# A change to a kernel

A Trainium2 kernel in raw Bass. Each change is traced through the code before it is run; then its result is given, and at the end why.

## The inputs

From the reference program:

~~~python
D_MODEL = 1024
BATCH = 1
SEQ = 1024
DEPTH = 2
DEC_BATCH = 8
DEC_SEQ = 16
PAST_LEN = 128
CHUNK = 64
Q_BLOCK = 128
N_MIXERS = 2
N_MLA = (DEPTH + 1) // 2
N_SB = DEPTH // 2
MLA_HEADS = 8
MLA_NOPE = 128
MLA_ROPE = 64
MLA_V = 128
MLA_Q_LORA = 512
MLA_KV_LORA = 256
MLA_IN = MLA_Q_LORA + MLA_KV_LORA + MLA_ROPE
ROPE_THETA = 10000.0
SB_HEADS = 16
SB_HEAD_DIM = 64
SB_WIDTH = SB_HEADS * SB_HEAD_DIM
D_FF = 4 * D_MODEL
EPS = 1e-6
kernel_name = 'hybrid_mla_stickbreaking_streaming_step'
_drawn_inputs = setup_inputs
def setup_inputs(seed: int = 0) -> dict:
    key = jax.random.key(seed)
    ks = jax.random.split(key, 24)
    f32 = jnp.float32
    def w(k, shape, fan_in):
        return jax.random.normal(k, shape, f32) * (fan_in ** -0.5)
    def gain(k, shape):
        return 1.0 + 0.1 * jax.random.normal(k, shape, f32)
    return {
        'x_prompt': jax.random.normal(ks[0], (BATCH, SEQ, D_MODEL), f32),
        'x_sample': jax.random.normal(ks[1], (DEC_BATCH, DEC_SEQ, D_MODEL), f32),
        'cache_mla_ckv': jax.random.normal(ks[2], (N_MLA, DEC_BATCH, PAST_LEN, MLA_KV_LORA), f32),
        'cache_mla_krope': jax.random.normal(ks[3], (N_MLA, DEC_BATCH, PAST_LEN, MLA_ROPE), f32),
        'cache_sb_k': jax.random.normal(ks[4], (N_SB, DEC_BATCH, PAST_LEN, SB_HEADS, SB_HEAD_DIM), f32),
        'cache_sb_v': jax.random.normal(ks[5], (N_SB, DEC_BATCH, PAST_LEN, SB_HEADS, SB_HEAD_DIM), f32),
        'norm_mix': gain(ks[6], (DEPTH, D_MODEL)),
        'norm_mlp': gain(ks[7], (DEPTH, D_MODEL)),
        'norm_final': gain(ks[8], (D_MODEL,)),
        'mla_w_in': w(ks[9], (N_MLA, D_MODEL, MLA_IN), D_MODEL),
        'mla_g_q': gain(ks[10], (N_MLA, MLA_Q_LORA)),
        'mla_w_qb': w(ks[11], (N_MLA, MLA_Q_LORA, MLA_HEADS * (MLA_NOPE + MLA_ROPE)), MLA_Q_LORA),
        'mla_g_kv': gain(ks[12], (N_MLA, MLA_KV_LORA)),
        'mla_w_kvb': w(ks[13], (N_MLA, MLA_KV_LORA, MLA_HEADS * (MLA_NOPE + MLA_V)), MLA_KV_LORA),
        'mla_w_o': w(ks[14], (N_MLA, MLA_HEADS * MLA_V, D_MODEL), MLA_HEADS * MLA_V),
        'sb_w_in': w(ks[15], (N_SB, D_MODEL, 3 * SB_WIDTH), D_MODEL),
        'sb_w_o': w(ks[16], (N_SB, SB_WIDTH, D_MODEL), SB_WIDTH),
        'mlp_w_up': w(ks[17], (DEPTH, D_MODEL, D_FF), D_MODEL),
        'mlp_w_down': w(ks[18], (DEPTH, D_FF, D_MODEL), D_FF),
    }
def setup_inputs(seed=0):
    import zlib
    import numpy as np
    out = dict(_drawn_inputs(seed))
    spreads = {}
    factors = {'mla_g_q': 3.319}
    for name, (base, spread) in spreads.items():
        noise = np.random.default_rng([zlib.crc32(name.encode()), seed]).standard_normal(out[name].shape)
        drawn = base * np.exp(spread * noise) if base else spread * noise
        out[name] = __import__('jax').numpy.asarray(drawn.astype(out[name].dtype))
    for name, factor in factors.items():
        out[name] = (out[name] * factor).astype(out[name].dtype)
    return out
~~~

## The kernel

This version passes the check below. Parts that the changes do not touch are left out, as marked.

~~~python
from contextlib import ExitStack
import numpy as np
import concourse.bass as bass
from concourse import mybir
F32 = mybir.dt.float32
F32R = mybir.dt.float32r
BF16 = mybir.dt.bfloat16
ACT = mybir.ActivationFunctionType
ALU = mybir.AluOpType
AX = mybir.AxisListType
P = 128
D_MODEL = 1024
# ... lines 13 to 16 left out
NT = NPT + 1
TOK = NT * P
HEADS, NOPE, ROPE, VDIM = 8, 128, 64, 128
Q_LORA, KV_LORA = 512, 256
QT, CT = Q_LORA // P, KV_LORA // P
# ... lines 22 to 26 left out
CHUNK = 64
MLA_SCALE = float((NOPE + ROPE) ** -0.5)
SB_SCALE = float(SB_DIM ** -0.5)
# ... lines 30 to 35 stand in the diff
    return ap.bitcast(F32)
def product(pe, out, w, m, start, stop, resumed=False):
    pe.matmul(out, w[0], m[0], start=start, stop=False, skip_group_check=resumed)
# ... lines 39 to 42 left out
class Signal:
    def __init__(self, nc, name, credit=0):
        self.sem, self.credit = nc.alloc_semaphore(name), credit
    def start(self, engine):
        engine.sem_inc(self.sem, self.credit)
# ... lines 48 to 53 stand in the diff
        x_in = [sb(f"a_x{u}", [P, D_MODEL]) for u in range(2)]
        square_junk = sb("a_junk", [P, D_MODEL])
        xn = sb("a_xn", [P, D_MODEL])
# ... lines 57 to 61 left out
        h_t = [[sb(f"a_h{u}{s}", [P, KT, P], F32R) for s in "hl"] for u in range(2)]
        w_in = sb("a_winh", [P, KT, MLA_IN], F32R)
        w_qr = sb("a_wqrh", [P, QT, HEADS * ROPE], F32R)
        with ExitStack() as before:
            w_in_raw = before.enter_context(nc.sbuf_tensor("a_winr", [P, KT, MLA_IN], F32))
            w_qr_raw = before.enter_context(nc.sbuf_tensor("a_wqrr", [P, QT, HEADS * ROPE], F32))
        w_in = [w_in, sb("a_winl", [P, KT, MLA_IN], F32R)]
        w_qr = [w_qr, sb("a_wqrl", [P, QT, HEADS * ROPE], F32R)]
# ... lines 70 to 74 left out
        qr = sb("a_qr", [P, HEADS * 2 * ROPE])
        qr_cos = sb("a_qrc", [P, HEADS * ROPE])
        qr_sin = sb("a_qrs", [P, HEADS * ROPE])
        qr_stack = [sb(f"a_qrst{u}", [P, HEADS, P], F32R) for u in range(2)]
# ... lines 79 to 82 left out
        bank = ctx.enter_context(nc.psum_tensor("a_ps", [P, 8, 512], F32))
        xt, a1, a2, cqt, ckt, qrp, qrt = (bank[:, 0:2, :], bank[:, 2, :], bank[:, 3, :], bank[:, 4, :],
                                          bank[:, 5, :], bank[:, 6, :], bank[:, 7, :])
# ... lines 86 to 99 stand in the diff
                 [(w_qr_raw[:, k, :], *(w[:, k, :] for w in w_qr)) for k in range(QT)]
        w_lo = [s["a_w_lo_pool"], s["a_w_lo_dve"]]
        x_rows = [io["x_prompt"][0, t * P:(t + 1) * P, :] for t in range(NPT)]
# ... lines 103 to 106 left out
        def _(sp):
            def load_x(t):
                if t >= 2:
                    sp.wait_ge(s["a_xn"], t - 1)
                sp.dma_start(x_in[t % 2][:], x_rows[t]).then_inc(s[f"a_x{t % 2}"], 16)
            def load_w(n):
                if n < KT:
                    dst, src = pieces[n][0], io["mla_w_in"][0, n * P:(n + 1) * P, :]
                else:
                    k = n - KT
                    src = io["mla_w_qb"][0, k * P:(k + 1) * P, :].rearrange(
                        "p (h c) -> p h c", h=HEADS)[:, :, NOPE:]
# ... lines 119 to 146 left out
            def store_q(t):
                sp.wait_ge(s["a_qrt_lo"], 2 * (t + 1))
# ... lines 149 to 162 left out
            sp.wait_ge(s["a_next_w"], 48)
        @block.scalar
        def _(act):
# ... lines 166 to 178 left out
            def latents_hi(t):
                act.wait_ge(s["a_cqt"], t + 1)
                act.copy(cqT[0][:, :, t * P:(t + 1) * P],
                         cqt.rearrange("p (k c) -> p k c", k=QT)).then_inc(s["a_cq_hi"], 1)
# ... lines 183 to 186 left out
            def q_rope_hi(t, b):
# ... lines 188 to 190 left out
                act.copy(qr_stack[t % 2][:, 4 * b:4 * b + 4, :], rotary_bank(t, b).rearrange(
                    "p (k c) -> p k c", k=4)).then_inc(s["a_qrt_hi"], 1)
            def weights_hi(n):
                act.wait_ge(w_arrived[n], 16)
                raw, hi, _ = pieces[n]
                act.copy(hi, raw).then_inc(s["a_w_hi"], 1)
# ... lines 197 to 205 left out
            for t in range(NT):
# ... lines 207 to 221 left out
                act.wait_ge(s["a_cq_sq"], t + 1)
                act.activation(square_junk[:, 0:KV_LORA], a2[:, 0:KV_LORA], ACT.Square,
# ... lines 224 to 229 stand in the diff
                    q_rope_hi(t, b)
        @block.gpsimd
        def _(pool):
# ... lines 233 to 241 left out
            def weights_rest(n):
                pool.wait_ge(s["a_w_hi"], n + 1)
                raw, hi, lo = pieces[n]
                pool.tensor_tensor(lo, raw, f32(hi), ALU.subtract).then_inc(w_lo[0], 1)
# ... lines 246 to 257 left out
        def _(dve):
            def normalise_x(t):
# ... lines 260 to 262 left out
                dve.scalar_tensor_tensor(out=xn[:], in0=x_in[t % 2][:], scalar=rs[:, t, 0:1],
                                         in1=gain_x[:], op0=ALU.mult, op1=ALU.mult).then_inc(s["a_xn"], 1)
            def h_lo(t):
                for b in range(2):
                    dve.wait_ge(s["a_h_hi"], 2 * t + b + 1)
                    dst = [h_t[t % 2][i][:, 4 * b:4 * b + 4, :] for i in range(2)]
                    dve.tensor_tensor(dst[1], xt[:, b, :].rearrange("p (k c) -> p k c", k=4),
                                      f32(dst[0]), ALU.subtract).then_inc(s["a_h_lo"], 1)
            def latents_lo(t):
                cols = slice(t * P, (t + 1) * P)
                dve.wait_ge(s["a_cq_hi"], t + 1)
                dve.tensor_tensor(cqT[1][:, :, cols], cqt.rearrange("p (k c) -> p k c", k=QT),
                                  f32(cqT[0][:, :, cols]), ALU.subtract).then_inc(s["a_cq_lo"], 1)
                dve.wait_ge(s["a_ck_hi"], 2 * (t + 1))
                dve.tensor_tensor(ckvT[1][:, :, cols], ckt[:, 0:CT * P].rearrange("p (k c) -> p k c", k=CT),
                                  f32(ckvT[0][:, :, cols]), ALU.subtract).then_inc(s["a_ck_lo"], 1)
                dve.tensor_tensor(krT[1][:, cols], ckt[:, CT * P:CT * P + P],
                                  f32(krT[0][:, cols]), ALU.subtract).then_inc(s["a_ck_lo"], 1)
# ... lines 281 to 294 left out
            def q_rope_lo(t, b):
                dve.wait_ge(s["a_qrt_hi"], 2 * t + b + 1)
                low = qr_stack[t % 2][ROPE:P, 4 * b:4 * b + 4, :]
                dve.tensor_tensor(low, rotary_bank(t, b)[ROPE:P, :].rearrange("p (k c) -> p k c", k=4),
                                  f32(low), ALU.subtract).then_inc(s["a_qrt_lo"], 1)
            def weights_rest(n):
                dve.wait_ge(s["a_w_hi"], n + 1)
                raw, hi, lo = pieces[n]
                dve.tensor_tensor(lo, raw, f32(hi), ALU.subtract).then_inc(w_lo[1], 1)
# ... lines 304 to 312 left out
            def rotate_queries(t):
                waits = [("a_qr", t + 1)]
                if t >= 1:
                    waits += [("a_qrot", t), ("a_qrt", 2 * t)]
                rotate(qr[:], (qr_cos[:], qr_sin[:]), queries_bank(t), HEADS, t, "a_qr_mul", "a_qrot", waits)
            for t in range(NT):
# ... lines 319 to 327 left out
                if t >= 2:
                    q_rope_lo(t - 2, 0)
# ... lines 330 to 335 left out
                dve.scalar_tensor_tensor(out=ckv[t % 2][:], in0=a2[:, 0:KV_LORA],
                                         scalar=rs[:, t, 2:3], in1=gain_kv[:],
                                         op0=ALU.mult, op1=ALU.mult).then_inc(s["a_ckv"], 1)
                waits = [("a_kr", t)] if t >= 1 else []
                rotate(kr[t % 2][:], (kr_cos[:], kr_sin[:]), a2[:, KV_LORA:KV_LORA + ROPE], 1, t,
# ... lines 341 to 354 stand in the diff
                pe.wait_ge(s["a_xn"], t + 1)
                for b in range(2):
                    if t >= 1:
                        pe.wait_ge(s["a_h_lo"], 2 * (t - 1) + b + 1)
                    for k in range(4):
                        last = pe.transpose(xt[:, b, k * P:(k + 1) * P],
                                            xn[:, (4 * b + k) * P:(4 * b + k + 1) * P], ident[:])
                    last.then_inc(s["a_xt"], 1)
            def transpose_latents(t):
# ... lines 364 to 366 left out
                for k in range(QT):
                    last = pe.transpose(cqt[:, k * P:(k + 1) * P], cq[:, k * P:(k + 1) * P], ident[:])
# ... lines 369 to 382 left out
            def transpose_rotary(t, b):
                pe.wait_ge(s["a_qrot"], t + 1)
                if rotary_bank(t, b) is qrt and 2 * t + b >= 1:
                    pe.wait_ge(s["a_qrt_lo"], 2 * t + b - (t == NT - 1))
                for k in range(4):
                    h = 4 * b + k
                    last = pe.transpose(rotary_bank(t, b)[:, k * P:(k + 1) * P], qr[:, h * P:(h + 1) * P], ident[:])
                last.then_inc(s["a_qrt"], 1)
            def project(t, out, c0, c1, done, emptied):
# ... lines 392 to 394 left out
                for k in range(KT):
                    if t == 0:
                        pe.wait_ge(w_lo[k % 2], k // 2 + 1)
                    last = product(pe, out[:, 0:c1 - c0], [h[:, k, :] for h in h_t[t % 2]],
                                   [w[:, k, c0:c1] for w in w_in], k == 0, k == KT - 1)
                last.then_inc(s[done], 1)
# ... lines 401 to 409 stand in the diff
                    transpose_latents(t - 1)
                project(t, a2, Q_LORA, MLA_IN, "a_a2", [("a_kr", t)] if t else [])
                if t >= 2:
                    transpose_rotary(t - 2, 1)
                if t == 1:
                    for w in w_lo:
                        pe.wait_ge(w, NW // 2)
# ... lines 417 to 427 stand in the diff
    first = P if keys == 640 else 0
    chunks, at = [], first
# ... lines 430 to 432 left out
        at = end
# ... lines 434 to 443 left out
def raw_weights(nc, ctx):
    return [ctx.enter_context(nc.sbuf_tensor(f"raw_{n}", shape, F32)) for n, shape in (
        ("wq", [P, QT, 2, NOPE]), ("wkv", [P, CT, 2, NOPE + VDIM]))]
def load_raw_weights(sp, io, raw, i, wq_in, wkv_in):
    for a in range(2):
        sp.dma_start(raw[0][:, :, a, :], io["mla_w_qb"][0].rearrange(
            "(k p) (h c) -> p k h c", p=P, h=HEADS)[:, :, 2 * i + a, 0:NOPE]).then_inc(wq_in, 16)
    sp.dma_start(raw[1][:].rearrange("p k a c -> p k (a c)"), io["mla_w_kvb"][0].rearrange(
        "(k p) n -> p k n", p=P)[:, :, bass.ds(i * 2 * (NOPE + VDIM), 2 * (NOPE + VDIM))]).then_inc(wkv_in, 16)
def mla_attention_stage(nc, io, scratch, raw, q_rope_out, o_out):
    PAIRS = HEADS // 2
    Q_TASKS, K_TASKS, V_TASKS = 2 * 3, 2 * 2, NPT // 2
    PROJ = Q_TASKS + K_TASKS + V_TASKS
    QK = Q_TASKS + K_TASKS
    WEIGHTS_AT = 6
    TAIL = {13: (0, 1), 14: (2, 3), 15: (4, 5, 6, 7), 16: (8, 9)}
    with nc.cleanup_on_exit(), ExitStack() as ctx:
        def sb(name, shape, dt=F32):
            return ctx.enter_context(nc.sbuf_tensor(name, shape, dt))
        wq_raw, wkv_raw = raw
        wq = [sb(f"b_wq{s}", [P, QT, 2, NOPE], F32R) for s in "hl"]
        wkv = [sb(f"b_wkv{s}", [P, CT, 2, NOPE + VDIM], F32R) for s in "hl"]
        qn = [sb(f"b_qn{s}", [P, 2, TOK], F32R) for s in "hl"]
        kn = [sb(f"b_kn{s}", [P, 2, SEQ], F32R) for s in "hl"]
        v = [sb(f"b_v{s}", [P, NPT, 2 * VDIM], F32R) for s in "hl"]
        qr = sb("b_qr", [P, 2, SEQ], F32R)
        prob = [sb(f"b_p{u}", [P, SEQ]) for u in range(3)]
        pt = [[sb(f"b_pt{u}{s}", [P, NPT, GQ], F32R) for s in "hl"] for u in range(2)]
# ... lines 472 to 474 left out
        w_four = sb("b_w_four", [P, CT, 4, NOPE + VDIM])
        w_two = raw[0][:].rearrange("p k a c -> p (k a c)").rearrange("p (k n) -> p k n", k=CT)
        bank = ctx.enter_context(nc.psum_tensor("b_ps", [P, 8, 512], F32))
# ... lines 478 to 482 left out
        w_hi, w_lo = signal("b_w_hi"), signal("b_w_lo")
# ... lines 484 to 504 left out
        def _(sp):
# ... lines 506 to 510 left out
            def store(i, g):
                o_done.wait(sp, i * GROUPS + g + 1)
                cols = slice((g % 4) * GQ, (g % 4 + 1) * GQ)
                sp.dma_start(scratch["oT"][2 * i + g // 4, :, cols], o_st[g % 2][:]).then_inc(
                    o_out[g % 2].sem, 16)
            for x in o_out:
                x.start(sp)
            sp.sem_inc(wq_in.sem, 32)
            sp.sem_inc(wkv_in.sem, 16)
            sp.wait_ge(q_rope_out[0].sem, 16 * ((NT + 1) // 2))
            sp.wait_ge(q_rope_out[1].sem, 16 * (NT // 2))
            load_rotary(0)
            w_lo.wait(sp, 2)
            load_weights(1)
            def body(i, more_weights, more_pairs):
                for g in range(GROUPS - 1):
                    store(i, g)
                if more_weights:
                    w_lo.wait(sp, 2 * (i + 2))
# ... lines 530 to 534 left out
            def load_sample_weights():
                rows = io["mla_w_kvb"][0].rearrange("(k p) n -> p k n", p=P)
                four = 4 * (NOPE + VDIM)
                sp.dma_start(w_four[:].rearrange("p k h c -> p k (h c)"), rows[:, :, 0:four]).then_inc(
                    smp_w_in.sem, 16)
                w_lo.wait(sp, 2 * PAIRS)
                sp.dma_start(w_two, rows[:, :, four:four + 2 * (NOPE + VDIM)]).then_inc(smp_w_in.sem, 16)
# ... lines 542 to 548 left out
        def _(act):
            exp_done.start(act)
            o_done.start(act)
            def project_hi(i, n):
                proj.wait(act, PROJ * i + n + 1)
                ps = project_bank(n)
                if n < Q_TASKS:
# ... lines 556 to 559 left out
                elif n < Q_TASKS + K_TASKS:
                    a, c = (n - Q_TASKS) // 2, (n - Q_TASKS) % 2
                    act.copy(kn[0][:, a, c * 512:(c + 1) * 512], ps).then_inc(proj_hi.sem, 1)
                else:
                    t = 2 * (n - Q_TASKS - K_TASKS)
                    act.copy(v[0][:, t:t + 2, :], ps.rearrange("p (t c) -> p t c", t=2)).then_inc(
                        proj_hi.sem, 1)
# ... lines 567 to 572 stand in the diff
                def exponential(n):
                    first, _, used = score_columns(n % NPT)
                    nbias.wait(act, STEPS * i + n + 1)
# ... lines 576 to 590 left out
                def output(g):
                    pv_done.wait(act, GROUPS * i + g + 1)
                    o_out[g % 2].wait(act, 16 * (GROUPS // 2 * i + g // 2))
# ... lines 594 to 599 left out
                for n in range(STEPS):
                    if n + 2 < STEPS:
                        exponential(n + 2)
                    if n == WEIGHTS_AT and not last:
                        weights_hi(i + 1)
# ... lines 605 to 608 left out
                        output(n // 2 - 1)
                    for m in TAIL.get(n, ()) if not last else ():
                        project_hi(i + 1, m)
# ... lines 612 to 618 stand in the diff
        @block.vector
        def _(dve):
# ... lines 621 to 626 stand in the diff
            def project_lo(i, n):
                proj_hi.wait(dve, PROJ * i + n + 1)
                if n < Q_TASKS and n % 3 == 2:
                    q_smp_done.wait(dve, 2 * i + n // 3 + 1)
                ps = project_bank(n)
                if n < Q_TASKS:
                    a, c = n // 3, n % 3
                    out, hi, src = (*(x[:, a, c * 384:(c + 1) * 384] for x in qn[::-1]), ps[:, 0:384])
                elif n < Q_TASKS + K_TASKS:
                    a, c = (n - Q_TASKS) // 2, (n - Q_TASKS) % 2
                    out, hi, src = (*(x[:, a, c * 512:(c + 1) * 512] for x in kn[::-1]), ps)
                else:
                    t = 2 * (n - Q_TASKS - K_TASKS)
                    out, hi, src = (*(x[:, t:t + 2, :] for x in v[::-1]),
                                    ps.rearrange("p (t c) -> p t c", t=2))
                dve.tensor_tensor(out, src, f32(hi), ALU.subtract).then_inc(proj_lo.sem, 1)
# ... lines 643 to 648 stand in the diff
                def maximum(n):
                    first, _, used = score_columns(n % NPT)
                    s_done.wait(dve, STEPS * i + n + 1)
# ... lines 652 to 664 left out
                def transposed_lo(n):
                    g, at = n // 2, (n % 2) * P
                    for j, task in enumerate(transpose_tasks(n)):
# ... lines 668 to 671 left out
                        dve.tensor_tensor(lo, task_bank(m)[:, 0:len(task) * P].rearrange(
                            "p (s c) -> p s c", c=P), f32(hi), ALU.subtract).then_inc(t_lo.sem, 1)
# ... lines 674 to 680 left out
                for n in range(STEPS):
# ... lines 682 to 685 left out
                    if n == WEIGHTS_AT and not last:
                        weights_lo(i + 1)
                    transposed_lo(n)
                    for m in TAIL.get(n, ()) if not last else ():
# ... lines 690 to 696 stand in the diff
        @block.tensor
        def _(pe):
            proj.start(pe)
            pv_done.start(pe)
            def project(i, n, first=False):
# ... lines 702 to 710 left out
                if n < Q_TASKS:
                    a, c = n // 3, n % 3
                    for k in range(QT):
                        last = product(pe, ps[:, 0:384], [w[:, k, a, :] for w in wq],
# ... lines 715 to 728 left out
            def body(i, is_last):
# ... lines 730 to 772 left out
                for n in range(STEPS):
# ... lines 774 to 783 left out
                    if n == min(TAIL) and not is_last:
                        w_lo.wait(pe, 2 * (i + 2))
                    for m in TAIL.get(n, ()) if not is_last else ():
                        project(i + 1, m)
# ... lines 788 to 795 stand in the diff
def mla_sample_stage(nc, io, scratch, w_four, raw, w_o, mla_out, stored):
    assert (PAST + DEC_SEQ - 1) // CHUNK <= PAST // CHUNK
    with nc.cleanup_on_exit(), ExitStack() as ctx:
        def sb(name, shape, dt=F32):
            return ctx.enter_context(nc.sbuf_tensor(name, shape, dt))
        def signal(name, credit=0):
            return Signal(nc, name, credit)
        wkT = sb("c_wkT", [P, HEADS, CT, P])
# ... lines 804 to 806 left out
        qr = sb("c_qr", [P, DEC_BATCH, HEADS, DEC_SEQ])
# ... lines 808 to 831 left out
        bank = ctx.enter_context(nc.psum_tensor("c_ps", [P, 8, 512], F32))
# ... lines 833 to 839 left out
        pv_done, lat_out, o_done, o_out = (signal(f"c_{n}") for n in ("pv", "lo", "o", "oo"))
# ... lines 841 to 844 left out
        def _(sp):
            sp.dma_start(qr_in[:], scratch["qr"][:, :, SMP].rearrange("h p c -> p h c")).then_inc(
# ... lines 847 to 853 left out
            sp.wait_ge(mla_out[0].sem, mla_out[0].credit + stores)
            sp.wait_ge(mla_out[1].sem, mla_out[1].credit + stores)
            for u in range(KT):
                sp.dma_start(w_o_raw[u][:], w_o[u * P:(u + 1) * P, :]).then_inc(w_o_in[u].sem, 16)
            o_out.wait(sp, 2)
            sp.dma_start(scratch["oT"][:, :, SMP].rearrange("h p c -> p h c"), o_all[:]).then_inc(
                stored.sem, 16)
        @block.scalar
        def _(act):
# ... lines 863 to 883 left out
            def latents(b):
                pv_done.wait(act, b + 1)
                act.copy(latent[:, :, :, b * DEC_SEQ:(b + 1) * DEC_SEQ],
                         bank[:, 6 + b % 2, 0:CT * P].rearrange("p (k h q) -> p k h q", k=CT, h=HEADS)).then_inc(
# ... lines 888 to 907 left out
            for j in range(2):
                o_done.wait(act, j + 1)
                act.copy(o_all[:, 4 * j:4 * j + 4, :], bank[:, 4 + j, :].rearrange(
                    "p (h c) -> p h c", h=4)).then_inc(o_out.sem, 1)
        @block.gpsimd
        def _(pool):
            for u in range(KT):
                w_o_hi.wait(pool, u + 1)
                hi, lo = w_o_split[u]
                pool.tensor_tensor(lo[:], w_o_raw[u][:], f32(hi[:]), ALU.subtract).then_inc(w_o_lo.sem, 1)
# ... lines 918 to 949 left out
        def _(pe):
# ... lines 951 to 1016 left out
            for j in range(2):
                for c in range(4):
                    h = 4 * j + c
                    for k in range(CT):
                        last = pe.matmul(bank[:, 4 + j, c * P:(c + 1) * P], w_kvb(k, h)[:, NOPE:],
                                         latent[:, k, h, :], start=k == 0, stop=k == CT - 1)
# ... lines 1023 to 1029 stand in the diff
                 ("P7", "S3", "T3"), ("P3", "S4", "B22"), ("P4", "A22", "T4"))
TOKEN_OPERANDS = tuple(a for _, a, _ in DOWN_PRODUCTS)
WEIGHT_OPERANDS = tuple(b for _, _, b in DOWN_PRODUCTS) + ("B12",)
# ... lines 1033 to 1039 left out
def output_and_mlp_stage(nc, io, scratch, layer, w_o, loaded, made, load_x, tokens, next_gain, prompt_out, sample_out):
# ... lines 1041 to 1051 left out
    with nc.cleanup_on_exit(), ExitStack() as ctx:
        def place(n, shape, at, dt=F32):
# ... lines 1054 to 1120 left out
        bank = ctx.enter_context(nc.psum_tensor(f"{name}_ps", [P, 8, 512], F32))
# ... lines 1122 to 1125 left out
        w_hi, w_lo = signal("whi"), [signal("wlo_pool"), signal("wlo_dve")]
# ... lines 1127 to 1226 left out
        def _(sp):
# ... lines 1228 to 1275 left out
            for t in range(NT):
                sp.wait_ge(added.sem, 2 * (t + 1))
                sp.dma_start(scratch["x"][t], x[:, t, :]).then_inc(x_out[t].sem, 16)
# ... lines 1279 to 1284 left out
            def store_u_sums(p):
                for i, n in enumerate(("S1", "S2", "S3", "S4")):
                    sp.wait_ge(u_summed.sem, u_sum_at(p, n))
                    sp.dma_start(scratch["u"][3 + i, p], u_st[3 + i][:]).then_inc(u_out[3 + i].sem, 16)
            def store_sample_u(p):
                sp.wait_ge(us_lo.sem, p + 1)
                for i in range(2):
                    sp.dma_start(scratch["us"][i, p], f32(us_st[i][:])).then_inc(us_out.sem, 16)
# ... lines 1293 to 1302 left out
            def load_sample_tokens(c):
                for i in range(2):
                    sp.dma_start(f32(tok8[c % 2][i][:]).rearrange("p (j x) t -> p j x t", j=2),
                                 scratch["us"][i, 2 * c:2 * c + 2].rearrange("j p x t -> p j x t")).then_inc(
# ... lines 1307 to 1343 left out
            def reload_x(i):
# ... lines 1345 to 1347 left out
                sp.dma_start(x[:, tiles, :], scratch["x"][tiles].rearrange("t p d -> p t d")).then_inc(
# ... lines 1349 to 1404 left out
        def _(act):
# ... lines 1406 to 1471 left out
            for k in range(len(made), KT):
                if k >= len(loaded):
                    act.wait_ge(w_in[k].sem, 16)
                act.copy(w_o_parts[k][0][:], w_o_raw[k]).then_inc(w_hi.sem, 1)
# ... lines 1476 to 1640 left out
        def _(pool):
# ... lines 1642 to 1649 left out
            for k in range(len(made), KT, 2):
                pool.wait_ge(w_hi.sem, k + 1 - len(made))
                hi, lo = w_o_parts[k]
                pool.tensor_tensor(lo[:], w_o_raw[k], f32(hi[:]), ALU.subtract).then_inc(w_lo[0].sem, 1)
            def feature_sums(t):
# ... lines 1655 to 1657 left out
                pool.tensor_tensor(t3_raw[:, q, 1], sum_2[:], kept[:, q, 0, :].rearrange("p (k c) -> p k c", k=4),
                                   ALU.subtract).then_inc(sum34_done.sem, 1)
                pool.tensor_tensor(t4_raw[:, q], kept[:, q, 1, :].rearrange("p (k c) -> p k c", k=4), sum_2[:],
                                   ALU.subtract).then_inc(sum34_done.sem, 1)
            def up_sums(p, which):
                for n in which:
# ... lines 1664 to 1673 left out
                    pool.tensor_tensor(up_sum[n][:], up_source(ins[0], p), up_source(ins[1], p),
                                       ALU.add if n == "S1" else ALU.subtract).then_inc(up_summed.sem, 1)
# ... lines 1676 to 1697 left out
            pool.tensor_tensor(lo[:], weight_source(0, "B11")[:], f32(hi[:]), ALU.subtract).then_inc(wt_lo["B11"].sem, 1)
# ... lines 1699 to 1710 left out
        def _(dve):
# ... lines 1712 to 1717 left out
            def output_lo(t):
                parts, raw, cols = place_of(t)
                if t == 0:
                    for part_k in range(2):
                        ks = slice(part_k * KT // 2, (part_k + 1) * KT // 2)
                        dve.wait_ge(o_hi.sem, part_k + 1)
                        dve.tensor_tensor(parts[1][:, ks, cols], raw[:, ks, cols], f32(parts[0][:, ks, cols]),
                                          ALU.subtract).then_inc(o_lo.sem, 1)
                    return
                dve.wait_ge(o_hi.sem, t + 2)
                dve.tensor_tensor(parts[1][:, :, cols], raw[:, :, cols], f32(parts[0][:, :, cols]),
                                  ALU.subtract).then_inc(o_lo.sem, 1)
# ... lines 1730 to 1733 left out
            def feature_sums(t):
# ... lines 1735 to 1737 left out
                dve.tensor_tensor(raw[:, 0:4, cols], turn_bank(t, 0),
                                  kept[:, q, 0, :].rearrange("p (k c) -> p k c", k=4), ALU.subtract).then_inc(
# ... lines 1740 to 1745 left out
                dve.tensor_tensor(sum_2[:], turn_bank(t, 1), raw[:, 0:4, cols], ALU.subtract).then_inc(
                    sum2_done.sem, 1)
            def features_lo(t, pieces=range(4)):
                parts, raw, cols = place_of(t)
                prompt_2 = QUARTER <= t < NPT
                for b in range(int(prompt_2), 2):
                    if 0 in pieces:
                        dve.wait_ge(f_hi.sem, low_parts(t) + b + 1 - int(prompt_2))
                        hi, lo = (y[:, 4 * b:4 * b + 4, cols] for y in parts)
                        dve.tensor_tensor(lo, turn_bank(t, b), f32(hi), ALU.subtract).then_inc(f_lo.sem, 1)
# ... lines 1756 to 1758 left out
                if 1 in pieces:
                    dve.wait_ge(t_hi.sem, 3 * q + 1)
                    dve.wait_ge(sum2_done.sem, q + 1)
                    dve.tensor_tensor(parts[1][:, 0:4, cols], raw[:, 0:4, cols], f32(parts[0][:, 0:4, cols]),
                                      ALU.subtract).then_inc(t_lo.sem, 1)
                if 2 in pieces:
                    dve.wait_ge(t_hi.sem, 3 * q + 2)
                    dve.tensor_tensor(t3[:, q, 1], t3_raw[:, q, 1], f32(t3[:, q, 0]), ALU.subtract).then_inc(
                        t_lo.sem, 1)
                if 3 in pieces:
                    dve.wait_ge(t_hi.sem, 3 * q + 3)
                    dve.tensor_tensor(t2[:, q, 1], sum_2[:], f32(t2[:, q, 0]), ALU.subtract).then_inc(t_lo.sem, 1)
            if made:
                output_lo(0)
            for k in range(len(made) + 1, KT, 2):
                dve.wait_ge(w_hi.sem, k + 1 - len(made))
                hi, lo = w_o_parts[k]
                dve.tensor_tensor(lo[:], w_o_raw[k], f32(hi[:]), ALU.subtract).then_inc(w_lo[1].sem, 1)
# ... lines 1777 to 1781 left out
            def first_up_sums():
# ... lines 1783 to 1787 left out
                dve.tensor_tensor(up_sum["S2"][:], up_source("S1", 0), up_source("A11", 0), ALU.subtract).then_inc(
                    up_summed.sem, 1)
            def up_operand_lo(n, p):
                dve.wait_ge(up_hi.sem, up_at(n, p))
                dve.tensor_tensor(up[n][1], up_source(n, p), f32(up[n][0]), ALU.subtract).then_inc(
# ... lines 1793 to 1813 left out
            def sample_lo(p):
                dve.wait_ge(us_hi.sem, p + 1)
                after(dve, us_out, 32 * p)
                dve.tensor_tensor(us_st[1][:], up_banks(p)[3][:, 2 * P:4 * P].rearrange("p (j c) -> p j c", j=2),
                                  f32(us_st[0][:]), ALU.subtract).then_inc(us_lo.sem, 1)
# ... lines 1819 to 1852 left out
            def fourth_features_lo(quarters):
                for q in quarters:
                    dve.wait_ge(t4_hi.sem, q + 1)
                    dve.tensor_tensor(t4[1][:, q], t4_raw[:, q], f32(t4[0][:, q]), ALU.subtract).then_inc(
                        t4_lo.sem, 1)
            def token_lo(g, n):
                dve.wait_ge(tok_hi[n].sem, g + 1)
                hi, lo = token_slot(g, n)
                dve.tensor_tensor(lo[:], token_raw(g, n)[0][:], f32(hi[:]), ALU.subtract).then_inc(tok_lo[n].sem, 1)
            def weight_lo(c, n):
# ... lines 1863 to 1866 left out
                dve.tensor_tensor(lo[:], weight_source(c, n)[:], f32(hi[:]), ALU.subtract).then_inc(wt_lo[n].sem, 1)
            def weight_sum(c, n):
# ... lines 1869 to 1893 left out
                dve.tensor_tensor(out[:], a[:], b[:], ALU.subtract).then_inc(wt_sum[n].sem, 1)
# ... lines 1895 to 2228 left out
    k = [ctx.enter_context(nc.sbuf_tensor(f"{name}_k{s}", [P, 2, SEQ], F32R)) for s in "hl"]
# ... lines 2230 to 2246 left out
def sb_input_stage(nc, io, scratch, h_t, sample, ahead, last_rows):
# ... lines 2248 to 2275 left out
    with nc.cleanup_on_exit(), ExitStack() as ctx:
        def sb(name, shape, dt=F32, stack=ctx):
            return stack.enter_context(nc.sbuf_tensor(name, shape, dt))
# ... lines 2279 to 2292 left out
        half_st = [[sb(f"d_half{u}{s}", [P, WIDTH], F32R) for s in "hl"] for u in range(3)]
        bank = ctx.enter_context(nc.psum_tensor("d_ps", [P, 8, 512], F32))
        w_in = [signal(f"d_w_in{u}") for u in range(2 * PIECES)]
        w_hi, w_lo = signal("d_w_hi"), [signal("d_wlo_dve"), signal("d_wlo_pool")]
# ... lines 2297 to 2317 left out
        def _(sp):
# ... lines 2319 to 2346 left out
            for n in range(N):
# ... lines 2348 to 2359 left out
                if n == PRELOAD_AT:
# ... lines 2361 to 2364 left out
                    load_queries_keys(sp, scratch, first_pair, 0, first_in.sem)
# ... lines 2366 to 2371 left out
        def _(act):
            def weights_hi(piece):
                if piece >= len(ahead):
                    w_in[piece % (2 * PIECES)].wait(act, 16 * loads(piece))
                act.copy(w[piece % (2 * PIECES)][1][:], raw_piece(piece)).then_inc(w_hi.sem, 1)
# ... lines 2377 to 2406 left out
        def weights_rest(engine, piece):
            w_hi.wait(engine, piece + 1)
            _, hi, lo = w[piece % (2 * PIECES)]
            engine.tensor_tensor(lo[:], raw_piece(piece), f32(hi[:]), ALU.subtract).then_inc(
                w_lo[lo_maker(piece)[0]].sem, 1)
# ... lines 2412 to 2417 left out
        def _(dve):
            for piece in range(0, PIECES, 2):
                weights_rest(dve, piece)
            for n in range(N):
                kind, g, t = TASKS[n]
                hi, lo = (x[:, 0:COLS] for x in half_st[n % 3])
                if to_halves(n):
# ... lines 2425 to 2427 left out
                    dve.tensor_tensor(lo, task_bank(n)[:, 0:lo.shape[1]], f32(hi), ALU.subtract).then_inc(
                        lo_out.sem, 1)
                if n >= 1 and turned(n - 1):
                    hi, lo = half_st[(n - 1) % 3]
                    kt_hi.wait(dve, count(turned, n))
                    dve.tensor_tensor(lo[:], turn_bank(n - 1 - K_FIRST), f32(hi[:]), ALU.subtract).then_inc(
                        kt_lo.sem, 1)
        @block.tensor
        def _(pe):
# ... lines 2437 to 2448 left out
            for n in range(N):
# ... lines 2450 to 2455 left out
                for k in range(KT):
                    if n == FIRST[g] and k % 2 == 0:
                        maker, made = lo_maker(g * PIECES + k // 2)
                        w_lo[maker].wait(pe, made)
# ... lines 2460 to 2538 left out
def sb_attention_stage(nc, io, scratch, first_pair, sample, w_o, rows_in, o_out, smp_stored):
# ... lines 2540 to 2546 left out
    with nc.cleanup_on_exit(), ExitStack() as ctx:
        def sb(name, shape, dt=F32):
            return ctx.enter_context(nc.sbuf_tensor(name, shape, dt))
# ... lines 2550 to 2575 left out
        bank = ctx.enter_context(nc.psum_tensor("e_ps", [P, 8, 512], F32))
# ... lines 2577 to 2655 left out
        def _(sp):
            def store(i, g):
# ... lines 2658 to 2660 left out
                sp.dma_start(rows[:, short:tall + 1:tall - short], o_st[g % 4][:]).then_inc(
                    o_out[g % 4].sem, 16)
# ... lines 2663 to 2677 left out
            def next_pair(i, pair):
                s_done.wait(sp, CHUNKS * i + CHUNKS // 2 * (pair + 1))
                load_queries_keys(sp, scratch, operands[pair], 2 * i + pair + 2, qk_in[pair].sem)
# ... lines 2681 to 2715 left out
            sp.sem_inc(qk_in[0].sem, 16 * QK_LOADS)
            sp.sem_inc(v_in[0].sem, 16)
# ... lines 2718 to 2724 left out
            load_queries_keys(sp, scratch, operands[1], 1, qk_in[1].sem)
# ... lines 2726 to 2732 left out
        def _(act):
# ... lines 2734 to 2767 left out
            def output(i, g):
                pv_done.wait(act, S.GROUPS * i + g + 1)
                o_out[g % 4].wait(act, 16 * (S.GROUPS // 4 * i + g // 4))
# ... lines 2771 to 3010 left out
def build(nc, io):
    with nc.cleanup_on_exit(), ExitStack() as ctx:
        def sb(name, shape, dt=F32):
            return ctx.enter_context(nc.sbuf_tensor(name, shape, dt))
# ... lines 3015 to 3018 left out
        scratch = {
            "qr": nc.dram_tensor("scratch_qr", (HEADS, P, TOK), F32, kind="Internal").ap(),
            "oT": nc.dram_tensor("scratch_oT", (KT, P, TOK), F32, kind="Internal").ap(),
        }
        for name, shape in (("sb_q", (SB_HEADS // 2, 2, P, TOK)), ("sb_k", (SB_HEADS // 2, 2, P, SEQ))):
            scratch[name] = nc.dram_tensor(f"scratch_{name}", shape, F32, kind="Internal").ap()
        for name, shape in (("x", (NT, P, D_MODEL)), ("u", (7, PAIRS_FF, P, HALF_TOK)),
                            ("us", (2, PAIRS_FF, P, 2, P))):
            scratch[name] = nc.dram_tensor(f"scratch_{name}", shape, F32, kind="Internal").ap()
        q_rope_out = [Signal(nc, f"st_qr{u}") for u in range(2)]
        mla_out = [Signal(nc, f"st_mla{u}", 16) for u in range(2)]
        mla_smp_out, sb_rows_out = Signal(nc, "st_mla_smp"), Signal(nc, "st_sb_rows")
        sb_out, sb_smp_out = [Signal(nc, f"st_sb{u}", 16) for u in range(4)], Signal(nc, "st_sb_smp")
        with ExitStack() as mla:
            io["cqT"] = [mla.enter_context(nc.sbuf_tensor(f"cqT{s}", [P, QT, TOK], F32R)) for s in "hl"]
            io["ckvT"] = [mla.enter_context(nc.sbuf_tensor(f"ckvT{s}", [P, CT, TOK], F32R)) for s in "hl"]
            io["krT"] = [mla.enter_context(nc.sbuf_tensor(f"krT{s}", [P, TOK], F32R)) for s in "hl"]
            raw = raw_weights(nc, mla)
            mla_input_stage(nc, io, scratch, raw, q_rope_out)
            io["q_smp"] = mla.enter_context(nc.sbuf_tensor("q_smp", [P, HEADS, P], F32))
            w_four = mla_attention_stage(nc, io, scratch, raw, q_rope_out, mla_out)
            w_o_made = mla_sample_stage(nc, io, scratch, w_four, raw, io["mla_w_o"][0], mla_out, mla_smp_out)
        io["x_at"] = nc.sbuf_base
        io["x"] = sb("x", [P, NT, D_MODEL])
        with ExitStack() as first:
            tokens = tokens_split(nc, first, "h0")
            ahead = output_and_mlp_stage(nc, io, scratch, 0, io["mla_w_o"][0], [], w_o_made, True, tokens,
                                         io["norm_mix"][1:2, :], [], mla_smp_out)
            with ExitStack() as heads:
                sample = sample_rows(nc, heads, "d")
                first_pair = sb_input_stage(nc, io, scratch, tokens[1], sample, ahead, sb_rows_out)
        w_o_loaded = sb_attention_stage(nc, io, scratch, first_pair, sample, io["sb_w_o"][0], sb_rows_out, sb_out,
                                        sb_smp_out)
        output_and_mlp_stage(nc, io, scratch, 1, io["sb_w_o"][0], w_o_loaded, [], False, None,
# ... lines 3053 to 3086 left out
    arrays, io = {}, {}
# ... lines 3088 to 3093 left out
        io[name] = nc.dram_tensor(name, shape, F32, kind="ExternalOutput").ap()
# ... lines 3095 to 3097 left out
~~~

## The check

Each version is built for the chip and then run in the instruction-level simulator with its race detector on. The run must end, and the outputs must be finite and agree with the reference within bounds. A version can fail by a data race, a semaphore race, a deadlock, NaN or inf, wrong values, a read of memory that it has not written, or a refusal by the build. The simulator fills memory that was never written with NaN and refuses most reads of bytes that still belong to an earlier tile.

## Change 1, to the kernel above

~~~diff
--- before.py
+++ after.py
@@ -30,6 +30,7 @@
 MASKED = -1e30
 KEYS = PAST + DEC_SEQ
 GQ = 2 * P
+KIB = 1024
 def semaphores(nc, names):
     return {n: nc.alloc_semaphore(n) for n in names.split()}
 def f32(ap):
@@ -48,6 +49,7 @@
     def wait(self, engine, count):
         engine.wait_ge(self.sem, count + self.credit)
 def mla_input_stage(nc, io, scratch, raw, q_rope_out):
+    next_at = nc.sbuf_base + 4 * KIB
     with nc.cleanup_on_exit(), ExitStack() as ctx:
         def sb(name, shape, dt=F32):
             return ctx.enter_context(nc.sbuf_tensor(name, shape, dt))
@@ -86,14 +88,16 @@
         def queries_bank(t):
             return a1 if t == NT - 1 else qrp
         def rotary_bank(t, b):
-            return {(NT - 2, 1): xt[:, 0, :], (NT - 1, 1): a2}.get((t, b), qrt)
+            return {(NT - 2, 1): xt[:, 0, :], (NT - 1, 0): cqt, (NT - 1, 1): a2}.get((t, b), qrt)
         s = semaphores(nc, """a_const a_gain a_ident a_x0 a_x1 a_w_hi a_w_lo_pool a_w_lo_dve a_half a_sq a_mean a_rs a_xn a_xt
             a_h_hi a_h_lo a_a1 a_a2 a_cq_sq a_cq_mean a_cq_rs a_kv_sq a_kv_mean a_kv_rs a_cq a_ckv
             a_kr_mul a_kr a_cqt a_ckt a_cq_hi a_cq_lo a_ck_hi a_ck_lo a_qr a_qr_mul a_qrot a_qrt
-            a_qrt_hi a_qrt_lo a_next_w a_st0 a_st1""")
+            a_qrt_hi a_qrt_lo a_next_w a_next_hi a_st0 a_st1""")
         s.update({f"a_stq{u}": x.sem for u, x in enumerate(q_rope_out)})
         cqT, ckvT, krT = io["cqT"], io["ckvT"], io["krT"]
         ident = io["ident"]
+        wq_first = [nc.alloc_sbuf_tensor_at(f"a_next_wq{u}", [P, QT, 2, NOPE], F32R, offset=next_at + 4 * KIB * u)
+                    for u in range(2)]
         NW = KT + QT
         w_arrived = [nc.alloc_semaphore(f"a_w{n}") for n in range(NW)]
         pieces = [(w_in_raw[:, k, :], *(w[:, k, :] for w in w_in)) for k in range(KT)] + \
@@ -224,6 +228,9 @@
                                accum_out=sums[:, t, 2:3]).then_inc(s["a_kv_sq"], 1)
                 if t >= 2:
                     q_rope_hi(t - 2, 1)
+            act.wait_ge(s["a_next_w"], 48)
+            act.wait_ge(s["a_xn"], NT - 1)
+            act.copy(wq_first[0][:], raw[0][:]).then_inc(s["a_next_hi"], 1)
             latents_hi(NT - 1)
             for t in (NT - 2, NT - 1):
                 for b in range(2):
@@ -341,14 +348,16 @@
                        "a_kr_mul", "a_kr", waits)
                 if t >= 2:
                     q_rope_lo(t - 2, 1)
-                if t >= 1:
+                if 1 <= t < NT - 1:
                     rotate_queries(t - 1)
+            dve.wait_ge(s["a_next_hi"], 1)
+            dve.tensor_tensor(wq_first[1][:], raw[0][:], f32(wq_first[0][:]), ALU.subtract)
             latents_lo(NT - 1)
-            for b in range(2):
-                q_rope_lo(NT - 2, b)
+            rotate_queries(NT - 2)
             rotate_queries(NT - 1)
-            for b in range(2):
-                q_rope_lo(NT - 1, b)
+            for t in (NT - 2, NT - 1):
+                for b in range(2):
+                    q_rope_lo(t, b)
         @block.tensor
         def _(pe):
             def transpose_x(t):
@@ -401,9 +410,11 @@
             pe.wait_ge(s["a_ident"], 16)
             transpose_x(0)
             for t in range(NT):
-                if t + 1 < NT:
+                if 1 <= t < NT - 1:
                     transpose_x(t + 1)
                 project(t, a1, 0, Q_LORA, "a_a1", [("a_cq", t)] if t else [])
+                if t == 0:
+                    transpose_x(1)
                 if t >= 2:
                     transpose_rotary(t - 2, 0)
                 if t >= 1:
@@ -417,11 +428,10 @@
                 if t >= 1:
                     rotary_queries(t - 1)
             transpose_latents(NT - 1)
-            for b in range(2):
-                transpose_rotary(NT - 2, b)
             rotary_queries(NT - 1)
-            for b in range(2):
-                transpose_rotary(NT - 1, b)
+            for t in (NT - 2, NT - 1):
+                for b in range(2):
+                    transpose_rotary(t, b)
 def score_columns(q):
     used = (q + 1) * P
     keys = max(used, 2 * P)
@@ -567,6 +577,8 @@
             def weights_hi(i):
                 wq_in.wait(act, 32 * (i + 1))
                 act.copy(wq[0][:], wq_raw[:]).then_inc(w_hi.sem, 1)
+                wkv_hi(i)
+            def wkv_hi(i):
                 wkv_in.wait(act, 16 * (i + 1))
                 act.copy(wkv[0][:], wkv_raw[:]).then_inc(w_hi.sem, 1)
             def body(i, last):
@@ -612,7 +624,8 @@
                 output(GROUPS - 1)
                 for m in TAIL[STEPS] if not last else ():
                     project_hi(i + 1, m)
-            weights_hi(0)
+            act.sem_inc(w_hi.sem, 1)
+            wkv_hi(0)
             for n in range(QK):
                 project_hi(0, n)
             pairs(act, body)
@@ -621,6 +634,7 @@
             nmax.start(dve)
             proj_lo.start(dve)
             t_lo.start(dve)
+            dve.sem_inc(w_lo.sem, 1)
             for u in range(2):
                 for x in pt[u]:
                     dve.memset(f32(x[:, 0, 0:P]), 0.0).then_inc(zero_done.sem, 1)
@@ -643,6 +657,8 @@
             def weights_lo(i):
                 w_hi.wait(dve, 2 * i + 1)
                 dve.tensor_tensor(wq[1][:], wq_raw[:], f32(wq[0][:]), ALU.subtract).then_inc(w_lo.sem, 1)
+                wkv_lo(i)
+            def wkv_lo(i):
                 w_hi.wait(dve, 2 * i + 2)
                 dve.tensor_tensor(wkv[1][:], wkv_raw[:], f32(wkv[0][:]), ALU.subtract).then_inc(w_lo.sem, 1)
             def body(i, last):
@@ -690,7 +706,7 @@
                         project_lo(i + 1, m)
                 for m in TAIL[STEPS] if not last else ():
                     project_lo(i + 1, m)
-            weights_lo(0)
+            wkv_lo(0)
             for n in range(QK):
                 project_lo(0, n)
             pairs(dve, body)
@@ -788,8 +804,10 @@
                 values(GROUPS - 1)
                 for m in TAIL[STEPS] if not is_last else ():
                     project(i + 1, m)
-            w_lo.wait(pe, 2)
+            w_lo.wait(pe, 1)
             for n in range(QK):
+                if n == Q_TASKS:
+                    w_lo.wait(pe, 2)
                 project(0, n, True)
             pairs(pe, body)
     return w_four
@@ -1023,7 +1041,6 @@
                 last.then_inc(o_done.sem, 1)
     return w_o_split
 PAIRS_FF = D_FF // (2 * P)
-KIB = 1024
 U_STORED = ("A11", "A22", "A12", "S1", "S2", "S3", "S4")
 OPERANDS_UP = ("A11", "A12", "A21", "A22", "S1", "S2", "S3", "S4")
 DOWN_PRODUCTS = (("P1", "A11", "B11"), ("P2", "A12", "B21"), ("P6", "S2", "T2"), ("P5", "S1", "T1"),
~~~

### Trace

1. Hunks in order.
   - `KIB` moves to the top of the file.
   - `next_at = nc.sbuf_base + 4 * KIB` is taken at stage A's entry.
   - `rotary_bank` sends (NT-1,0) to `cqt`; semaphore `a_next_hi` is new; `wq_first[0..1]` are placed at `next_at` and `next_at + 4 KiB`.
   - ACT: two waits and a copy into `wq_first[0]` before `latents_hi(NT-1)`.
   - DVE: the last loop trip no longer rotates; a subtract into `wq_first[1]` is added; the tail is reordered.
   - PE: `transpose_x(1)` moves behind the first `project`; `rotary_queries(NT-1)` moves ahead of `transpose_rotary(NT-2, ·)`.
   - Stage B: pair 0's wq split is dropped, replaced by `sem_inc` on `w_hi` and `w_lo`; `wkv_hi` and `wkv_lo` are factored out; PE waits for `w_lo` 1, then 2 at `n == Q_TASKS`.
   - The later `KIB` line goes.

2. Addresses: does stage B's `wq` sit where `wq_first` was written? `raw` is allocated before stage A, so stage A's base is after it. Between the stages only `q_smp` is allocated: 8·128·4 = 4096 bytes. Stage B's first tensors are `b_wqh` and `b_wql`, each 4·2·128·4 = 4096 bytes. They land at base+4K and base+8K, exactly `next_at` and `next_at + 4 KiB`. Shape and dtype agree (`[P, QT, 2, NOPE]`, F32R), as does the layout of `raw[0]`. All printed sizes here are multiples of 512 bytes, so padding does not shift them.

3. What do these bytes hold in stage A? The first allocations are `x_in[0]` (base to 4K), `x_in[1]` (4K to 8K), `square_junk` (8K to 12K) and `xn` (12K on). So `wq_first[0]` covers `x_in[1]` exactly, and `wq_first[1]` covers `square_junk` exactly.

4. Can ACT's copy hit live `x_in[1]`? With NT = 9, odd tiles are 1, 3, 5, 7; tile 8 uses `x_in[0]`. `act.wait_ge(s["a_xn"], NT - 1)` asks for 8, reached when `normalise_x(7)` finishes. Tile 7's DMA preceded that read, and ACT's square of tile 7 fed the `rs` it uses. No later load targets buffer 1. The count 8 is exact.

5. Can DVE's subtract hit a late `square_junk` write? ACT's last one is the KV square at t = 8, carrying `a_kv_sq`. DVE's `ckv` normalisation at t = 8 uses `rs[:, t, 2:3]`, derived from that sum, and precedes the subtract in DVE's program. `a_next_hi` also comes from an ACT instruction issued later. The junk write is finished by data dependence, though the intermediate waits are left out. `f32(wq_first[0])` is covered by `a_next_hi` ≥ 1. Both subtract inputs are SBUF tensors at partition 0, so the start-quadrant rule for VectorE is met.

6. Is `raw[0]` loaded? `a_next_w` 48 is the total of three DMAs of `load_raw_weights`, the same total SP awaits at its end. Waiting for the full total avoids the shared-semaphore trap: the Trainium skill's DMA page says partial counts do not tell which bytes landed. Where SP issues these loads is left out. If it were behind the final `store_q`, ACT would block; no printed line shows that.

7. Tail, PE side: `transpose_latents(8)`, `rotary_queries(8)`, rotary (7,0), (7,1), (8,0), (8,1). DVE side: `latents_lo(8)`, rotate 7, rotate 8, then four `q_rope_lo`. Is there a cycle?
   - `latents_lo(8)` needs ACT's hi copies, which need `transpose_latents(8)`.
   - Rotate 7 waits `a_qr` 8 (`rotary_queries(7)` in the t = 8 trip), `a_qrot` 7 and `a_qrt` 14; (6,1) was transposed in the t = 8 trip.
   - PE (7,0) waits `a_qrot` 8 and, in `qrt`, `a_qrt_lo` 14, reached by `q_rope_lo(6,1)` in DVE's last trip.
   - (7,1) is in `xt[:, 0, :]`, with no low-part wait.
   - Rotate 8 waits `a_qr` 9, `a_qrot` 8 and `a_qrt` 16, which follows from the two lines above.
   - (8,0) and (8,1) wait `a_qrot` 9 only; neither `is qrt`, so the `a_qrt_lo` wait is skipped.
   - Then the low parts follow ACT's hi copies. Every wait is supplied earlier; the chain is acyclic.

8. Would `rotary_queries(8)` waiting on `a_qrot` 8 close a cycle, its waits being left out? Rotate 7 needs `transpose_latents(8)`, ACT's new copy behind `a_next_hi` and loop work, so even that wait is met.

9. Banks. Is bank 4 (`cqt`) free for (8,0)? Its last readers are ACT's `latents_hi(8)` and DVE's `latents_lo(8)`. The latter waits `a_cq_hi` 9, and precedes rotate 8 on DVE. VectorE's queue is strict FIFO, but completion should come from a semaphore: rotate 8 waits `a_qr` 9, produced by PE products over tile 8's latents, whose low part carries `a_cq_lo`. That product must have waited for it; the line itself is left out. Bank 3 (`a2`) was read for tile 8 before `latents_lo(8)`, and `transpose_latents(8)` consumed those outputs. Bank 0 was drained by `h_lo(8)` before `project(8)`. Bank 2 (`a1`) was read by tile 8's cq normalisation, feeding `transpose_latents(8)`; `qrp` is separate and still holds tile 7 for rotate 7.

10. `qr` is a single buffer. Rotate 8 rewrites it only after `a_qrt` 16, so transposes (7,0) and (7,1) have finished reading. `qr_stack[1]` and `[0]` are filled in the old order 7, 8, so ACT's hidden store waits keep their sequence.

11. `transpose_x(1)` after `project(0, a1)`: trip 0 now projects first, and trips 1 to 7 transpose 2 to 8, so nothing is lost or doubled. `project(0)` needs `h_t[0]` and eight weight pieces, four per maker (`k // 2 + 1`). A cycle would need ACT, DVE or Pool to await `a_xt` 3 or 4 before making one of those pieces. Their preludes are left out; the printed helpers create no such order. The destination `xt` is guarded by `a_h_lo` 1 and 2.

12. Stage B counts. ACT's `sem_inc` gives `w_hi` 1, the wkv copy 2; `wkv_lo(0)` waits 2. Both come from ACT, and 2 needs both. DVE's `sem_inc` gives `w_lo` 1, `wkv_lo(0)` 2. PE's first wait 1 covers `wq`, written in stage A; tasks 0 to 5 read only `wq`, and from 6 `wkv` is behind wait 2. `w_lo.wait(sp, 2)` still protects both raw buffers. Pair 1: `w_hi` waits 3 and 4, `w_lo` 4; `wq_in` waits 64 = SP's 32 plus two DMAs. `2 * PAIRS` = 8 still holds.

13. The subtract into `wq_first[1]` has no increment. Its reader is PE in the next stage, across the block and `cleanup_on_exit` boundary, after further DVE work that stores await. `raw[0]`'s rewrite is likewise in the next stage.

14. Weighing: no failure follows from printed lines. Remaining exposure is hidden ordering: SP's load position and the weight preludes, either of which would mean a hang. The riskiest new access is `wq_first[0]` over `x_in[1]`, closed by `act.wait_ge(s["a_xn"], NT - 1)`; the reuse of `cqt` is closed by the `a_qrot` 9 chain. The forecast is a pass.

Verdict before the run: it passes the check (chance of passing: 80 in 100).

### Result

The version read memory that it had not written, or went out of bounds.

~~~text
RuntimeError: Attempt to read data for sbuf tensor b_wqh (id: 56) accessed memory that's potentially conflicting with
  - a_next_wq0_49 (line 99, 
~~~

## Trying a fix

The message, cut after "(line 99,", says a read through b_wqh meets bytes that conflict with a_next_wq0_49; line 99 belongs to the latter. In stage A, `act.copy(wq_first[0][:], raw[0][:])` writes a_next_wq0. Stage B allocates b_wqh over the same 4096 bytes, drops pair 0's split, and PE's `project(0, n, True)` reads `wq` through b_wqh, which nothing has written. Equal addresses do not hand the bytes from one tensor to another. The change set this off by dropping `weights_hi(0)` while leaving `wq` on fresh allocations. b_wql over a_next_wq1 has the same slip. Stage B has to use the tensors stage A wrote and keep their 8 KiB reserved. Returning the handles does that; allocating them with `sbuf_tensor` before stage A would cost stage A space.

~~~diff
--- before.py
+++ after.py
@@ -433,4 +433,5 @@
                 for b in range(2):
                     transpose_rotary(t, b)
+    return wq_first
 def score_columns(q):
     used = (q + 1) * P
@@ -461,5 +462,5 @@
     sp.dma_start(raw[1][:].rearrange("p k a c -> p k (a c)"), io["mla_w_kvb"][0].rearrange(
         "(k p) n -> p k n", p=P)[:, :, bass.ds(i * 2 * (NOPE + VDIM), 2 * (NOPE + VDIM))]).then_inc(wkv_in, 16)
-def mla_attention_stage(nc, io, scratch, raw, q_rope_out, o_out):
+def mla_attention_stage(nc, io, scratch, raw, wq, q_rope_out, o_out):
     PAIRS = HEADS // 2
     Q_TASKS, K_TASKS, V_TASKS = 2 * 3, 2 * 2, NPT // 2
@@ -472,5 +473,6 @@
             return ctx.enter_context(nc.sbuf_tensor(name, shape, dt))
         wq_raw, wkv_raw = raw
-        wq = [sb(f"b_wq{s}", [P, QT, 2, NOPE], F32R) for s in "hl"]
+        for s in "hl":
+            sb(f"b_wq{s}", [P, QT, 2, NOPE], F32R)
         wkv = [sb(f"b_wkv{s}", [P, CT, 2, NOPE + VDIM], F32R) for s in "hl"]
         qn = [sb(f"b_qn{s}", [P, 2, TOK], F32R) for s in "hl"]
@@ -3052,7 +3054,7 @@
             io["krT"] = [mla.enter_context(nc.sbuf_tensor(f"krT{s}", [P, TOK], F32R)) for s in "hl"]
             raw = raw_weights(nc, mla)
-            mla_input_stage(nc, io, scratch, raw, q_rope_out)
+            wq_first = mla_input_stage(nc, io, scratch, raw, q_rope_out)
             io["q_smp"] = mla.enter_context(nc.sbuf_tensor("q_smp", [P, HEADS, P], F32))
-            w_four = mla_attention_stage(nc, io, scratch, raw, q_rope_out, mla_out)
+            w_four = mla_attention_stage(nc, io, scratch, raw, wq_first, q_rope_out, mla_out)
             w_o_made = mla_sample_stage(nc, io, scratch, w_four, raw, io["mla_w_o"][0], mla_out, mla_smp_out)
         io["x_at"] = nc.sbuf_base
~~~

PE's reads and the later pairs' writes now go through the tensors stage A wrote. The unused b_wqh and b_wql still hold base+4K to base+12K, so every other address and the space total stay as they were. No count changes. The risks are a simulator objection to the overlapping reservation, and a fault hidden until now, such as the subtract into `wq_first[1]` that carries no increment across the stage boundary. Both look smaller than the fault removed. Chance of passing: 80 in 100.

The patched version passed the check.

The run confirms the ownership cause; it tests neither the subtract's missing increment alone nor a chip. The patch only quiets the check: addresses and instructions are unchanged, and it gives up none of the change. The subtract into `wq_first[1]` still has no increment. The lines that end stage A's block are not printed; the race detector reported nothing in the patched version.

## Why change 1 failed

The deciding rule is the check's own: most reads of bytes that still belong to an earlier tile are refused, and PE's product read through `b_wqh` is one of them. Before the change, `weights_hi(0)` and `weights_lo(0)` wrote `wq` inside stage B, and `w_lo.wait(pe, 2)` held pair 0's products behind both. By the code only the checker objects: the bytes read are those stage A wrote. A chip run is not shown (not run).

The trace in hindsight. Step 2 stopped short. It took equal addresses, shape and dtype as enough. Step 12 repeated the assumption with "covers `wq`, written in stage A". No step asked which tensor the later read names and who writes that tensor first. Step 14 is therefore false where it says "no failure follows from printed lines" and leaves only hidden ordering as exposure: the refused read follows from printed lines, and it, not `wq_first[0]` over `x_in[1]`, was the riskiest new access.

Step 13 rests on the boundary between the blocks, whose code is not printed. The subtract into `wq_first[1]` has no increment of its own and needs none: the counts that PE and the stores await at the end of stage A belong to later DVE instructions, whose completion covers it. The patched version keeps this arrangement and passed with the race detector on, so the subtract is not the fault that the message reports; its pass is not a chip run. The recounted semaphore values and buffer offsets (8, 14, 16, 64; 4 KiB steps) stand.

To carry over. When a write moves to an earlier stage through a second tensor placed at the same address, check that the later read uses the tensor that was written. Matching bytes do not satisfy a checker that tracks which tensor owns them.
